# A change to a kernel

A Trainium2 kernel in raw Bass. Each change is traced through the code before it is run; then its result is given, and at the end why.

## The inputs

From the reference program:

~~~python
D_MODEL = 1024
BATCH = 1
SEQ = 256
DEPTH = 2
HEAD_DIM = 64
D_MIX = D_MODEL
NSA_HEADS = (D_MIX // 2) // HEAD_DIM
NSA_KV_HEADS = 2
NSA_GROUP = NSA_HEADS // NSA_KV_HEADS
CMP_LEN = 32
CMP_STRIDE = 16
CMP_HIDDEN = 256
SLC_BLOCK = 64
SLC_TOPK = 16
WINDOW = 512
WIN_BLOCK = 128
SEL_QBLOCK = 64
N_BRANCH = 3
CONV_CH = D_MIX // 4
CONV_K = 31
RET_HEADS = (D_MIX // 4) // HEAD_DIM
RET_CHUNK = 128
ROPE_BASE = 10000.0
D_FF = ((8 * D_MODEL // 3 + 255) // 256) * 256
N_EXPERTS = 8
TOP_K = 2
MOE_BLOCK = 256
NSA_Q_W = NSA_HEADS * HEAD_DIM
NSA_KV_W = NSA_KV_HEADS * HEAD_DIM
NSA_GATE_W = NSA_HEADS * N_BRANCH
RET_W = RET_HEADS * HEAD_DIM
IN_SPLITS = (NSA_Q_W, NSA_KV_W, NSA_KV_W, NSA_KV_W, NSA_KV_W, NSA_KV_W, NSA_KV_W, NSA_GATE_W, 2 * CONV_CH, RET_W, RET_W, RET_W, RET_W)
D_IN = NSA_Q_W + 6 * NSA_KV_W + NSA_GATE_W + 2 * CONV_CH + 4 * RET_W
NEG_INF = -1e30
FORCE_SCORE = 1e9
EPS = 1e-6
kernel_name = 'hybrid_nsa_conformer_retention_moe'
def setup_inputs(seed: int = 0) -> dict:
    key = jax.random.key(seed)
    ks = jax.random.split(key, 20)
    L = DEPTH
    ND = (DEPTH + 1) // 2
    NM = DEPTH // 2
    nrm = lambda k, shape, s: jax.random.normal(k, shape, jnp.float32) * s
    return {
        'x': nrm(ks[0], (BATCH, SEQ, D_MODEL), 1.0),
        'ln_attn': 1.0 + nrm(ks[1], (L, D_MODEL), 0.1),
        'w_in': nrm(ks[2], (L, D_MODEL, D_IN), D_MODEL ** -0.5),
        'cmp_pe': nrm(ks[3], (L, 2, CMP_LEN, HEAD_DIM), 0.1),
        'cmp_w1': nrm(ks[4], (L, 2, CMP_LEN * HEAD_DIM, CMP_HIDDEN), (CMP_LEN * HEAD_DIM) ** -0.5),
        'cmp_w2': nrm(ks[5], (L, 2, CMP_HIDDEN, HEAD_DIM), CMP_HIDDEN ** -0.5),
        'conv_w': nrm(ks[6], (L, CONV_K, CONV_CH), CONV_K ** -0.5),
        'conv_b': nrm(ks[7], (L, CONV_CH), 0.02),
        'conv_ln_g': 1.0 + nrm(ks[8], (L, CONV_CH), 0.1),
        'conv_ln_b': nrm(ks[9], (L, CONV_CH), 0.02),
        'conv_pw': nrm(ks[10], (L, CONV_CH, CONV_CH), CONV_CH ** -0.5),
        'ret_gn': 1.0 + nrm(ks[11], (L, RET_W), 0.1),
        'w_out': nrm(ks[12], (L, D_MIX, D_MODEL), D_MIX ** -0.5),
        'ln_ffn': 1.0 + nrm(ks[13], (L, D_MODEL), 0.1),
        'ffn_w13': nrm(ks[14], (ND, D_MODEL, 2 * D_FF), D_MODEL ** -0.5),
        'ffn_w2': nrm(ks[15], (ND, D_FF, D_MODEL), D_FF ** -0.5),
        'router': nrm(ks[16], (NM, D_MODEL, N_EXPERTS), D_MODEL ** -0.5),
        'moe_w13': nrm(ks[17], (NM, N_EXPERTS, D_MODEL, 2 * D_FF), D_MODEL ** -0.5),
        'moe_w2': nrm(ks[18], (NM, N_EXPERTS, D_FF, D_MODEL), D_FF ** -0.5),
        'ln_final': 1.0 + nrm(ks[19], (D_MODEL,), 0.1),
    }
def setup_inputs(seed=0):
    import zlib
    import numpy as np
    out = dict(_drawn_inputs(seed))
    spreads = {}
    factors = {'conv_ln_b': 3.084}
    for name, (base, spread) in spreads.items():
        noise = np.random.default_rng([zlib.crc32(name.encode()), seed]).standard_normal(out[name].shape)
        drawn = base * np.exp(spread * noise) if base else spread * noise
        out[name] = __import__('jax').numpy.asarray(drawn.astype(out[name].dtype))
    for name, factor in factors.items():
        out[name] = (out[name] * factor).astype(out[name].dtype)
    return out
~~~

## The kernel

This version passes the check below. Parts that the changes do not touch are left out, as marked.

~~~python
from contextlib import ExitStack
import numpy as np
import concourse.bass as bass
from concourse import mybir
F32 = mybir.dt.float32
F32R = mybir.dt.float32r
BF16 = mybir.dt.bfloat16
I32 = mybir.dt.int32
ALU = mybir.AluOpType
ACT = mybir.ActivationFunctionType
AX = mybir.AxisListType
P = 128
D = 1024
T = 256
NT = T // P
KD = D // P
DEPTH = 2
HD = 64
HEADS = 8
HPG = 4
CMP_STRIDE, CMP_LEN, CMP_HID = 16, 32, 256
NBLK = T // CMP_STRIDE - CMP_LEN // CMP_STRIDE + 1
CB = 16
CONV_CH, CONV_K = 256, 31
NC = CONV_CH // P
RET_HEADS = 4
D_FF = 2816
FC = 256
STEPS = D_FF // FC
EXPERTS = 8
SCALE = HD ** -0.5
NEG = -1e30
EPS, LN_EPS = 1e-6, 1e-5
FFN_WORDS = 4832
ARENA = 22330
SLOTS = 3
SLOT = 6144
FFN_ITEM = KD * 2 * FC + (FC // P) * D
MIX_ITEMS = (KD * 768, KD * 768, KD * 536, KD * 768, 16 * CMP_HID + 2 * P, 16 * CMP_HID + 2 * HD + 2 * CONV_CH,
             KD * 512, KD * 512)
MIX_OFF = [sum(MIX_ITEMS[:n]) * P for n in range(len(MIX_ITEMS) + 1)]
MIX_FILLS = [len([m for m in range(len(MIX_ITEMS)) if m % SLOTS == s]) for s in range(SLOTS)]
FFN_FILLS = [len([m for m in range(STEPS) if m % SLOTS == s]) for s in range(SLOTS)]
CONSTS = {}
CONST_COLS = 0
for _name, _n in (("ident", P), ("causal", P), ("cmp_add", NT * CB), ("cmp_keep", NT * CB), ("head_block", HEADS),
                  ("cos", NT * HD), ("sin", NT * HD), ("decay", RET_HEADS * T), ("before", P), ("ones", P),
                  ("slot", NT * P), ("earlier", EXPERTS * EXPERTS)):
    CONSTS[_name] = (CONST_COLS, _n)
    CONST_COLS += _n
PARAMS = {}
PARAM_COLS = 0
for _name, _n in (("ln_attn", KD), ("ln_ffn", KD), ("pe", 2 * 16), ("conv_w", NC * CONV_K), ("conv_b", NC),
                  ("conv_g", NC), ("conv_beta", NC), ("ret_gn", RET_HEADS * HD)):
    PARAMS[_name] = (PARAM_COLS, _n)
    PARAM_COLS += _n
UNITS = [(br, g, i, c, n) for br in range(2) for g in range(2) for i, c, n in ((0, 0, 4), (1, 0, 2), (1, 2, 2))]
CONV_PARTS = 8
MIXER = [
    ("norm", 0), ("q", 0), ("q", 1), ("ks", 0), ("score", 0), ("kcv", 0), ("score", 1), ("probT", 0), ("vsw", 0),
    ("score", 2), ("gl", 0), ("probT", 1), ("pv", 0), ("cg", 0), ("score", 3), ("probT", 2), ("pv", 1), ("ca", 0),
    ("conv", 0), ("score", 4), ("probT", 3), ("pv", 2), ("rqk", 0), ("conv", 1), ("score", 5), ("probT", 4),
    ("pv", 3), ("rqk", 1), ("conv", 2), ("score", 6), ("probT", 5), ("pv", 4), ("hid", 0), ("conv", 3), ("retT", 0),
    ("score", 7), ("probT", 6), ("pv", 5), ("hid", 1), ("conv", 4), ("retT", 1), ("hidT", 0), ("score", 8),
    ("probT", 7), ("pv", 6), ("rvg", 0), ("conv", 5), ("hidT", 1), ("rets", 0), ("rets", 1), ("score", 9),
    ("probT", 8), ("pv", 7), ("cmpkv", 0), ("conv", 6), ("cscore", 0), ("score", 10), ("rvg", 1), ("probT", 9),
    ("pv", 8), ("rets", 2), ("rets", 3), ("score", 11), ("probT", 10), ("pv", 9), ("conv", 7), ("cprobT", 0),
    ("probT", 11), ("pv", 10), ("reto", 0), ("pv", 11), ("cpv", 0), ("cpv", 1), ("attn_sum", 0), ("attn_sum", 1),
    ("convT", 0), ("out", 0), ("retnorm", 0), ("convB", 0), ("out", 1), ("retcat", 0), ("conv_pw", 0),
    ("out_rest", 0), ("out_rest", 1), ("norm", 1)]
PSUM_GROUPS = {"norm": 4, "q": 1, "ks": 1, "score": 1, "kcv": 1, "cg": 1, "ca": 1, "probT": 1, "vsw": 1, "pv": 1,
               "rqk": 1, "rvg": 1, "gl": 1, "hid": 1, "hidT": 1, "cmpkv": 1, "retT": 1, "cscore": 2, "rets": 1, "cprobT": 1,
               "reto": 1, "cpv": 1, "convT": 1, "convB": 1, "attn_sum": 1, "conv_pw": 1, "retcat": 1, "out": 2,
               "conv": 0, "retnorm": 0, "out_rest": 0}
BANKS = 8
SCATTER = ((6, 7), (1, 3))
PIECE = 1024
UP = KD * 2 * FC // PIECE
DOWN = (FC // P) * D // PIECE
PIECES = UP + DOWN
PASS = STEPS * PIECES
LAST_READ = (("ks", 0, 0), ("ca", 0, 0), ("rqk", 1, 0), ("rvg", 1, 0), ("cmpkv", 0, 0), ("conv_pw", 0, 0),
             ("out", 0, 1), ("out", 1, 1))
LAST_STEP = [max(j for j in range(STEPS) if j % SLOTS == s) for s in range(SLOTS)]
LAST_ITEM = [max(m for m in range(len(MIX_ITEMS)) if m % SLOTS == s) for s in range(SLOTS)]
GROUP = {}
_n = 0
for _l in range(DEPTH):
    for _stage, _k in MIXER:
        for _j in range(PSUM_GROUPS[_stage]):
            GROUP[(_l, _stage, _k, _j)] = (_n % BANKS, _n // BANKS + 1)
            _n += 1
def up_at(j, p):
    return p if j == 0 else UP + (j - 1) * PIECES + p
def down_at(j, c):
    return up_at(j + 1, UP if j < STEPS - 1 else 0) + c
def spread(ap, axis, n):
    u = ap.unsqueeze(axis)
    shape = list(u.shape)
    shape[axis] = n
    return u.broadcast_to(shape)
def hybrid_trunk_kernel(nc, x_in, consts_in, params_in, mix_in, ffn_in, moe_in, router_in, final_in, out):
    with ExitStack() as ctx:
        def sb(name, shape, dt=F32):
            return ctx.enter_context(nc.sbuf_tensor(name, shape, dt))
        def sem(name):
            return ctx.enter_context(nc.semaphore(name))
        ps = ctx.enter_context(nc.psum_tensor("ps", [P, BANKS, 512], F32))
        ring = sb("ring", [P, SLOTS, SLOT])
        cst = sb("cst", [P, CONST_COLS])
        par = sb("par", [P, DEPTH, PARAM_COLS])
        router = sb("router", [P, KD, EXPERTS])
        gfin = sb("gfin", [P, D])
        x = sb("x", [P, NT, D])
        xn = sb("xn", [P, NT, D])
        hT_at = nc.sbuf_base
        hT = sb("hT", [P, KD, T])
        stat = sb("stat", [P, 4, NT])
        arena_at = nc.sbuf_base
        arena = sb("arena", [P, ARENA])
        def arena_of():
            at = [0]
            def view(name, shape):
                n = int(np.prod(shape[1:]))
                v = arena[:, at[0]:at[0] + n]
                at[0] += n
                assert at[0] <= ARENA, (name, at[0])
                dims = " ".join(f"a{i}" for i in range(1, len(shape)))
                return v.rearrange(f"p ({dims}) -> p {dims}", **{f"a{i}": shape[i] for i in range(1, len(shape))})
            return view
        mix = arena_of()
        qT = mix("qT", [P, HPG, T])
        kT = mix("kT", [P, 2, 2, T])
        vv = mix("vv", [P, NT, 2, 2, HD])
        gates = mix("gates", [P, NT, HEADS, 3])
        prob = mix("prob", [P, 3, 512])
        probT = mix("probT", [P, 3, 512])
        amax = mix("amax", [P, len(UNITS), HPG])
        nmax = mix("nmax", [P, len(UNITS), HPG])
        asum = mix("asum", [P, len(UNITS), HPG])
        arec = mix("arec", [P, len(UNITS), HPG])
        awgt = mix("awgt", [P, len(UNITS), HPG])
        obr = mix("obr", [P, 3, NT, HEADS, HD])
        catT = mix("catT", [P, KD, T])
        blocks = sb("blocks", [P, 2, 2, 8, 2, CB])
        hid = mix("hid", [P, 2, 2, 2 * CB])
        hidv = mix("hidv", [P, 4, HPG, CB])
        kc = mix("kc", [P, 2 * CB])
        vblk = mix("vblk", [P, HEADS, HD])
        cs = mix("cs", [P, NT, HEADS, CB])
        cs2 = mix("cs2", [P, NT, HEADS, CB])
        cprob = mix("cprob", [P, NT, HEADS, CB])
        cstat = mix("cstat", [P, 4, NT, HEADS])
        cprobT = mix("cprobT", [P, NT, P])
        sig = mix("sig", [P, NC, T])
        hc = sb("hc", [P, NC, CONV_K - 1 + T])
        cacc = mix("cacc", [P, 2, NC, T])
        cln = mix("cln", [P, NT, CONV_CH])
        hrow = cln[0:2 * CB, :, :]
        csq = mix("csq", [P, NT, CONV_CH])
        clst = mix("clst", [P, 5, NT])
        cact = mix("cact", [P, NC, T])
        rqk = mix("rqk", [P, NT, 2 * RET_HEADS, HD])
        rot = mix("rot", [P, 2, 2 * RET_HEADS, HD])
        rT = mix("rT", [P, 4, T])
        rv = mix("rv", [P, NT, RET_HEADS, HD])
        rgate = mix("rgate", [P, NT, RET_HEADS, HD])
        rp0 = mix("rp0", [P, RET_HEADS, T])
        rp1 = mix("rp1", [P, RET_HEADS, P])
        ro = mix("ro", [P, NT, RET_HEADS, HD])
        rsq = rp0[:, 0:2, :].rearrange("p i (h d) -> p i h d", h=RET_HEADS)
        rst = mix("rst", [P, 5, NT, RET_HEADS])
        ffn = arena_of()
        silu = ffn("silu", [P, NT, FC])
        gated = ffn("gated", [P, NT, FC])
        logit = ffn("logit", [P, NT, EXPERTS])
        rcmp = ffn("rcmp", [P, 3, NT, EXPERTS, EXPERTS])
        rwork = ffn("rwork", [P, 4, NT, EXPERTS])
        rmax = ffn("rmax", [P, 2, NT])
        sel = ffn("sel", [P, NT, EXPERTS])
        gate = ffn("gate", [P, NT, EXPERTS])
        rank = ffn("rank", [P, NT, EXPERTS])
        cmx = ffn("cmx", [P, 1])
        over = sb("over", [P, 1], I32)
        identb = sb("identb", [P, P], BF16)
        causalb = sb("causalb", [P, P], BF16)
        at_word = [2 * NT * FC + 544]
        def place(name, shape, dt, words):
            t = nc.alloc_sbuf_tensor_at(name, shape, dt, offset=arena_at + 4 * at_word[0])
            at_word[0] += words
            assert at_word[0] <= FFN_WORDS
            return t
        pick = place("pick", [P, NT, P], BF16, NT * P // 2)
        xb = [nc.alloc_sbuf_tensor_at("xb0", [P, NT, D], BF16, offset=hT_at),
              nc.alloc_sbuf_tensor_at("xb1", [P, NT, D], BF16, offset=hT_at + 2 * NT * D),
              place("xb2", [P, NT, D], BF16, NT * D // 2)]
        yeh, yel = place("yeh", [P, 2, 512], F32R, 1024), place("yel", [P, 2, 512], F32R, 1024)
        split_at = [FFN_WORDS]
        def split(name, shape):
            n = int(np.prod(shape[1:]))
            t = nc.alloc_sbuf_tensor_at(name, shape, F32R, offset=arena_at + 4 * split_at[0])
            split_at[0] += n
            assert split_at[0] <= ARENA
            return t
        wh, wl = split("wh", [P, PIECES, PIECE]), split("wl", [P, PIECES, PIECE])
        hTh, hTl = split("hTh", [P, KD, T]), split("hTl", [P, KD, T])
        gTh, gTl = split("gTh", [P, NT, FC // P, P]), split("gTl", [P, NT, FC // P, P])
        pickT = gTh[:, 1, :, :]
        res = xn
        bank_full = [sem(f"bank_full{b}") for b in range(BANKS)]
        bank_free = [sem(f"bank_free{b}") for b in range(BANKS)]
        slot_full = [sem(f"slot_full{s}") for s in range(SLOTS)]
        down_full = [sem(f"down_full{s}") for s in range(SLOTS)]
        s_in = sem("s_in")
        s_late = sem("s_late")
        s_x = sem("s_x")
        s_ss = sem("s_ss")
        s_ms = sem("s_ms")
        s_root = sem("s_root")
        s_xn = sem("s_xn")
        s_amax = sem("s_amax")
        s_exp = sem("s_exp")
        s_cs2 = sem("s_cs2")
        s_cexp = sem("s_cexp")
        s_cprob = sem("s_cprob")
        s_conv = sem("s_conv")
        s_cvar = sem("s_cvar")
        s_croot = sem("s_croot")
        s_cln = sem("s_cln")
        s_rvar = sem("s_rvar")
        s_rroot = sem("s_rroot")
        s_ret = sem("s_ret")
        s_osum = sem("s_osum")
        v_done = sem("v_done")
        s_zero = sem("s_zero")
        s_hTh = sem("s_hTh")
        s_hTl = sem("s_hTl")
        s_hi = sem("s_hi")
        s_lo = sem("s_lo")
        s_piece = sem("s_piece")
        s_silu = sem("s_silu")
        s_gated = sem("s_gated")
        s_gtp = sem("s_gtp")
        s_gTh = sem("s_gTh")
        s_gTl = sem("s_gTl")
        s_dense = sem("s_dense")
        s_logit = sem("s_logit")
        s_lcopy = sem("s_lcopy")
        s_m1 = sem("s_m1")
        s_rexp = sem("s_rexp")
        s_sel = sem("s_sel")
        s_rankp = sem("s_rankp")
        s_over = sem("s_over")
        s_pick = sem("s_pick")
        s_xb = sem("s_xb")
        s_xr = sem("s_xr")
        s_xb2 = sem("s_xb2")
        s_gather = sem("s_gather")
        s_xeh = sem("s_xeh")
        s_xel = sem("s_xel")
        s_spt = sem("s_spt")
        s_sptc = sem("s_sptc")
        s_yeh = sem("s_yeh")
        s_yel = sem("s_yel")
        s_scat = sem("s_scat")
        s_xadd = sem("s_xadd")
        s_last = sem("s_last")
        s_res = sem("s_res")
        s_out = sem("s_out")
        def const(name, n=None):
            a, w = CONSTS[name]
            return cst[:, a:a + (n or w)]
        def param(l, name):
            a, w = PARAMS[name]
            return par[:, l, a:a + w]
        ident = const("ident")
        INPUTS = 2
        def bank(l, stage, k=0, j=0):
            return ps[:, GROUP[(l, stage, k, j)][0], :]
        def full(eng, l, stage, k=0, j=0):
            b, n = GROUP[(l, stage, k, j)]
            eng.wait_ge(bank_full[b], n)
        def freed(eng, l, stage, k=0, j=0):
            b, n = GROUP[(l, stage, k, j)]
            eng.wait_ge(bank_free[b], n)
        def is_full(ins, l, stage, k=0, j=0):
            ins.then_inc(bank_full[GROUP[(l, stage, k, j)][0]], 1)
        def is_free(ins, l, stage, k=0, j=0):
            ins.then_inc(bank_free[GROUP[(l, stage, k, j)][0]], 1)
        def mix_fill(l, m):
            s = m % SLOTS
            return l * (MIX_FILLS[s] + FFN_FILLS[s]) + m // SLOTS + 1
        def item(m):
            return ring[:, m % SLOTS, 0:MIX_ITEMS[m]]
# ... lines 295 to 301 left out
                def load(j, last_piece, words, landed):
                    s = j % SLOTS
                    if j >= SLOTS:
                        sp.wait_ge(s_lo, q0 + (last_piece(j - SLOTS) + 1))
                    else:
                        full(sp, l, *LAST_READ[LAST_ITEM[s]])
                        if l:
                            sp.wait_ge(s_lo, q0 - PASS + (last_piece(LAST_STEP[s]) + 1))
                    sp.dma_start(ring[:, s, words], src(j)[:, words]).then_inc(landed[s], 16)
# ... lines 311 to 342 left out
        def _(pe):
            def mm(o, lhsT, rhs, first, last):
                return nc.tensor.matmul(o, lhsT, rhs, start=first, stop=last, skip_group_check=True)
            def flip(o, a):
                return nc.tensor.transpose(o, a, ident)
            def begin(l, stage, k=0, j=0):
                b, n = GROUP[(l, stage, k, j)]
                if n > 1:
                    pe.wait_ge(bank_free[b], n - 1)
                return ps[:, b, :]
            def landed(l, m):
                pe.wait_ge(slot_full[m % SLOTS], 16 * mix_fill(l, m))
            def width_major(o, m, width, col):
                w = item(m).rearrange("p (k n) -> p k n", k=KD)
                for k in range(KD):
                    last = mm(o, w[:, k, col:col + P], hT[:, k, :], k == 0, k == KD - 1)
                return last
            def token_major(o, m, i, col, n):
                w = item(m).rearrange("p (k n) -> p k n", k=KD)
                for k in range(KD):
                    last = mm(o, hT[:, k, i * P:(i + 1) * P], w[:, k, col:col + n], k == 0, k == KD - 1)
                return last
            def mixer(l):
                for stage, k in MIXER:
# ... lines 367 to 400 left out
                    elif stage == "rqk":
# ... lines 402 to 405 left out
                        is_full(token_major(o[:, 256:512], 2, k, 280, 256), l, stage, k)
                    elif stage == "rvg":
                        is_full(token_major(begin(l, stage, k), 3, k, 256, 512), l, stage, k)
                    elif stage == "gl":
# ... lines 410 to 412 left out
                        is_full(last, l, stage)
                    elif stage == "score":
                        br, g, i, c0, n = UNITS[k]
                        keys = (i + 1) * P
# ... lines 417 to 427 left out
                        is_full(last, l, stage, k)
                    elif stage == "probT":
                        br, g, i, c0, n = UNITS[k]
                        o = begin(l, stage, k)
# ... lines 432 to 434 left out
                        is_full(last, l, stage, k)
                    elif stage == "pv":
                        br, g, i, c0, n = UNITS[k]
                        o = begin(l, stage, k)
                        freed(pe, l, "probT", k)
                        if k == 0:
                            freed(pe, l, "vsw")
                        for c in range(n):
                            for t in range(i + 1):
                                q = c * (i + 1) + t
                                last = mm(o[:, c * HD:(c + 1) * HD], probT[:, k % 3, q * P:(q + 1) * P],
                                          vv[:, t, br, g, :], t == 0, t == i)
                        is_full(last, l, stage, k)
# ... lines 448 to 457 left out
                    elif stage == "hidT":
# ... lines 459 to 463 left out
                        is_full(last, l, stage, k)
                    elif stage == "cmpkv":
                        o = begin(l, stage)
                        freed(pe, l, "hidT", 0)
# ... lines 468 to 474 left out
                        is_full(last, l, stage)
                    elif stage == "cscore":
                        for g in range(2):
                            o = begin(l, stage, 0, g)
                            if g == 0:
                                freed(pe, l, "cmpkv")
                            lo = g * HD
                            for i in range(NT):
# ... lines 483 to 486 left out
                            is_full(last, l, stage, 0, g)
                    elif stage == "cprobT":
                        o = begin(l, stage)
                        pe.wait_ge(s_cprob, l + 1)
                        for i in range(NT):
                            last = flip(o[:, i * P:(i + 1) * P], cprob[:, i, :, :].rearrange("p h c -> p (h c)"))
                        is_full(last, l, stage)
                    elif stage == "cpv":
                        o = begin(l, stage, k)
                        if k == 0:
                            freed(pe, l, "cprobT")
                        last = mm(o, cprobT[:, k, :], vblk[:].rearrange("p h d -> p (h d)"), True, True)
                        is_full(last, l, stage, k)
                    elif stage == "retT":
# ... lines 501 to 505 left out
                        is_full(last, l, stage, k)
                    elif stage == "rets":
                        b, t = k % 2, k // 2
                        o = begin(l, stage, k)
# ... lines 510 to 516 left out
                        is_full(last, l, stage, k)
                    elif stage == "reto":
                        o = begin(l, stage)
                        for j in range(4):
                            freed(pe, l, "rets", j)
                        freed(pe, l, "rvg", 0)
                        freed(pe, l, "rvg", 1)
                        for h in range(RET_HEADS):
                            mm(o[:, h * HD:(h + 1) * HD], rp0[:, h, 0:P], rv[:, 0, h, :], True, True)
# ... lines 526 to 529 left out
                        is_full(last, l, stage)
                    elif stage == "convT":
                        o = begin(l, stage)
                        pe.wait_ge(s_conv, l + 1)
# ... lines 534 to 537 left out
                        is_full(last, l, stage)
                    elif stage == "convB":
                        o = begin(l, stage)
                        pe.wait_ge(s_cln, l + 1)
# ... lines 542 to 545 left out
                        is_full(last, l, stage)
                    elif stage == "conv_pw":
                        o = begin(l, stage)
                        freed(pe, l, "convB")
                        w = item(5)[:, 16 * CMP_HID + 2 * HD:].rearrange("p (c n) -> p c n", c=NC)
                        for m in range(NC):
# ... lines 552 to 554 left out
                        is_full(last, l, stage)
                    elif stage == "attn_sum":
                        o = begin(l, stage, k)
                        pe.wait_ge(s_osum, l * NT + k + 1)
# ... lines 559 to 561 left out
                        is_full(last, l, stage, k)
                    elif stage == "retcat":
                        o = begin(l, stage)
                        pe.wait_ge(s_ret, l + 1)
# ... lines 566 to 571 left out
                    elif stage == "out":
                        w = item(6 + k).rearrange("p (k n) -> p k n", k=KD)
                        if k == 0:
                            for i in range(NT):
                                freed(pe, l, "attn_sum", i)
                        landed(l, 6 + k)
                        for i in range(NT):
# ... lines 579 to 581 left out
                    elif stage == "out_rest":
                        w = item(6 + k).rearrange("p (k n) -> p k n", k=KD)
                        if k == 0:
                            freed(pe, l, "retcat")
                            freed(pe, l, "conv_pw")
                        for i in range(NT):
                            for c in range(KD // 2, KD):
# ... lines 589 to 591 left out
            def three(o, ah, al, bh, bl, first, final):
                mm(o, ah, bh, first, False)
                mm(o, ah, bl, False, False)
                return mm(o, al, bh, False, final)
            def up(tiles, p, r):
                for i in range(tiles):
                    for h in range(2):
                        k = 2 * p + h
                        w = slice(h * 512, (h + 1) * 512)
                        last = three(ps[:, i, :], hTh[:, k, i * P:(i + 1) * P], hTl[:, k, i * P:(i + 1) * P],
                                     wh[:, r, w], wl[:, r, w], k == 0, k == KD - 1)
                last.then_inc(s_piece, 1)
            def turn(tiles, u):
                for i in range(tiles):
                    pe.wait_ge(s_gated, u + i + 1)
                    for c in range(FC // P):
                        last = flip(ps[:, 2 + i, c * P:(c + 1) * P], gated[:, i, c * P:(c + 1) * P])
                    last.then_inc(s_gtp, 1)
            def down(tiles, q, c, r, first, final):
                pe.wait_ge(s_lo, q + 1)
                for i in range(tiles):
                    for n in range(2):
                        w = slice(n * 512, (n + 1) * 512)
                        last = three(ps[:, 4 + 2 * i + n, :], gTh[:, i, c, :], gTl[:, i, c, :], wh[:, r, w],
                                     wl[:, r, w], first and c == 0, final and c == DOWN - 1)
                last.then_inc(s_piece, 1)
# ... lines 618 to 635 left out
            def steps(tiles, u0, q0, before_sums=None):
                step(tiles, u0, q0, 1, before_sums=before_sums)
                with pe.Fori(0, (STEPS - 2) // SLOTS) as g:
                    for j in range(2, 2 + SLOTS):
                        step(tiles, u0, q0, j, g)
                turn(tiles, u0 + tiles * (STEPS - 1))
            def last_down(tiles, u0, q0):
                pe.wait_ge(s_gTl, u0 + tiles * STEPS)
                for c in range(DOWN):
                    at = down_at(STEPS - 1, c)
                    down(tiles, q0 + at, c, at % PIECES, False, True)
            def dense():
                pe.wait_ge(s_hTl, 4)
                step(NT, 0, 0, 0)
                steps(NT, 0, 0)
                last_down(NT, 0, 0)
            def gather(n):
                pe.wait_ge(s_pick, n + 1)
                for half in range(2):
                    for q in range(4):
                        c = 4 * half + q
                        for i in range(NT):
                            for part in range(3):
                                last = mm(ps[:, 6 + half, q * P:(q + 1) * P], xb[part][:, i, c * P:(c + 1) * P],
                                          pick[:, i, :], i == part == 0, i == NT - 1 and part == 2)
                    last.then_inc(s_gather, 1)
# ... lines 662 to 665 left out
                def pick_turned():
                    pe.wait_ge(s_xadd, 4 * ex + 1)
                    for i in range(NT):
                        last = mm(ps[:, 3, i * P:(i + 1) * P], pick[:, i, :], identb[:], True, True)
                    last.then_inc(s_spt, 1)
# ... lines 671 to 683 left out
            def experts(rnd):
                if rnd:
                    pe.wait_ge(s_xadd, 4 * EXPERTS + 1)
                else:
                    pe.wait_ge(s_xb2, NT)
                gather(rnd * EXPERTS)
                pe.wait_ge(s_xel, 2 * rnd * EXPERTS + 2)
                first = rnd * EXPERTS
                step(1, NT * STEPS + first * STEPS, PASS + first * PASS, 0)
                with pe.Fori(0, EXPERTS - 1) as e:
                    expert(e, rnd, True)
                expert(EXPERTS - 1, rnd, False)
# ... lines 696 to 720 left out
        def _(act):
            A = nc.scalar.activation
            def rms_squares(n):
                for i in range(NT):
                    A(xn[:, i, :], x[:, i, :], ACT.Square, accum_out=stat[:, 0, i:i + 1]).then_inc(s_ss, 1)
                act.wait_ge(s_ms, n + 1)
                A(stat[:, 2, :], stat[:, 1, :], ACT.Sqrt).then_inc(s_root, 1)
            def mixer(l):
                for stage, k in MIXER:
# ... lines 730 to 747 left out
                    elif stage == "vsw":
                        full(act, l, stage)
                        is_free(A(vv[:].rearrange("p i b g d -> p (i b g d)"), bank(l, stage), ACT.Copy), l, stage)
                    elif stage == "rvg":
                        full(act, l, stage, k)
                        o = bank(l, stage, k)
# ... lines 754 to 756 left out
                    elif stage == "gl":
                        full(act, l, stage)
                        is_free(A(gates[:].rearrange("p i h b -> p (i h b)"), bank(l, stage)[:, 0:NT * 24],
                                  ACT.Sigmoid), l, stage)
                    elif stage == "score":
                        br, g, i, c0, n = UNITS[k]
                        keys = (i + 1) * P
                        act.wait_ge(s_amax, l * len(UNITS) + k + 1)
                        if k >= 3:
                            full(act, l, "probT", k - 3)
                        for c in range(n):
                            last = A(prob[:, k % 3, c * keys:(c + 1) * keys],
# ... lines 769 to 772 left out
                        is_free(act.nop(), l, stage, k)
                    elif stage == "probT":
                        if k >= 3:
                            full(act, l, "pv", k - 3)
                        full(act, l, stage, k)
                        is_free(A(probT[:, k % 3, :], bank(l, stage, k), ACT.Copy), l, stage, k)
                    elif stage == "hid":
                        full(act, l, stage, k)
                        is_free(A(hrow[:, k, :], bank(l, stage, k)[0:2 * CB, 0:CMP_HID], ACT.Silu), l, stage, k)
                    elif stage == "hidT":
# ... lines 783 to 788 left out
                        is_free(ins, l, stage, k)
                    elif stage == "cscore":
                        act.wait_ge(s_cs2, l + 1)
                        A(cs[:], cs2[:], ACT.Exp).then_inc(s_cexp, 1)
                    elif stage == "cprobT":
                        full(act, l, stage)
                        is_free(A(cprobT[:], bank(l, stage)[:, 0:T].rearrange("p (i q) -> p i q", i=NT), ACT.Copy),
                                l, stage)
                    elif stage == "cpv":
                        full(act, l, stage, k)
                        is_free(A(obr[:, 2, k, :, :].rearrange("p h d -> p (h d)"), bank(l, stage, k), ACT.Copy),
                                l, stage, k)
                    elif stage == "retT":
                        full(act, l, stage, k)
                        is_free(A(rT[:, :, k * P:(k + 1) * P], bank(l, stage, k).rearrange("p (q t) -> p q t", q=4),
                                  ACT.Copy), l, stage, k)
                    elif stage == "convT":
                        act.wait_ge(s_cvar, l + 1)
                        A(clst[:, 3, :], clst[:, 2, :], ACT.Sqrt).then_inc(s_croot, 1)
                    elif stage == "retnorm":
                        act.wait_ge(s_rvar, l + 1)
                        A(rst[:, 3, :, :], rst[:, 2, :, :], ACT.Sqrt).then_inc(s_rroot, 1)
                    elif stage == "convB":
                        full(act, l, stage)
                        g, b = param(l, "conv_g"), param(l, "conv_beta")
# ... lines 814 to 816 left out
                        is_free(last, l, stage)
                    elif stage == "attn_sum":
                        full(act, l, stage, k)
                        is_free(A(catT[:, 0:4, k * P:(k + 1) * P],
                                  bank(l, stage, k).rearrange("p (q t) -> p q t", q=4), ACT.Copy), l, stage, k)
                    elif stage in ("conv_pw", "retcat"):
                        full(act, l, stage)
                        m = 4 if stage == "conv_pw" else 6
                        is_free(A(catT[:, m:m + 2, :], bank(l, stage).rearrange("p (q t) -> p q t", q=2), ACT.Copy),
                                l, stage)
            def hi(q, r, raw):
                if not isinstance(q, int) or q >= PIECES:
                    act.wait_ge(s_piece, q - (PIECES - 1))
                A(wh[:, r, :], raw, ACT.Copy).then_inc(s_hi, 1)
            def ups(q0, up0, j, parts, g=0):
                s = j % SLOTS
                if 0 in parts:
                    act.wait_ge(slot_full[s], 16 * (up0[s] + (j // SLOTS + 1) + g))
                for p in parts:
                    hi(q0 + up_at(j, p) + g * (SLOTS * PIECES), up_at(j, p) % PIECES,
                       ring[:, s, p * PIECE:(p + 1) * PIECE])
            def turned(tiles, u0, j, g=0):
                for i in range(tiles):
                    act.wait_ge(s_gtp, u0 + (j * tiles + i + 1) + g * (SLOTS * tiles))
                    A(gTh[:, i, :, :], ps[:, 2 + i, 0:FC].rearrange("p (c t) -> p c t", c=DOWN), ACT.Copy)\
                        .then_inc(s_gTh, 1)
            def steps(tiles, u0, q0, up0, down0, before_last=None):
                def downs(j, g):
                    s = j % SLOTS
                    act.wait_ge(down_full[s], 16 * (down0[s] + (j // SLOTS + 1) + g))
                    for c in range(DOWN):
                        hi(q0 + down_at(j, c) + g * (SLOTS * PIECES), down_at(j, c) % PIECES,
                           ring[:, s, (UP + c) * PIECE:(UP + c + 1) * PIECE])
                def hidden(j, g):
                    for i in range(tiles):
                        act.wait_ge(s_piece, q0 + (up_at(j, UP - 1) + 1) + g * (SLOTS * PIECES))
                        A(silu[:, i, :], ps[:, i, 0:FC], ACT.Silu).then_inc(s_silu, 1)
                def step(j, g):
                    hidden(j - 1, g)
                    ups(q0, up0, j, range(UP // 2, UP), g)
                    turned(tiles, u0, j - 1, g)
                    downs(j - 1, g)
# ... lines 859 to 867 left out
            def dense():
                ups(0, MIX_FILLS, 0, range(UP))
                for q in range(4):
                    i, half = divmod(q, 2)
                    freed(act, 0, "norm", 1, q)
                    z = (slice(None), slice(4 * half, 4 * half + 4), slice(i * P, (i + 1) * P))
                    A(hTh[z], hT[z], ACT.Copy).then_inc(s_hTh, 1)
                ups(0, MIX_FILLS, 1, range(UP // 2))
                steps(NT, 0, 0, MIX_FILLS, [0] * SLOTS)
                turned(NT, 0, STEPS - 1)
            def fills(ex):
                return ([mix_fill(1, LAST_ITEM[s]) + FFN_FILLS[s] * ex for s in range(SLOTS)],
                        [FFN_FILLS[s] * (ex + 1) for s in range(SLOTS)])
            def picked(n):
                for half in range(2):
                    act.wait_ge(s_gather, 2 * n + (half + 1))
                    for q in range(4):
                        c = 4 * half + q
                        last = A(hTh[:, c, 0:P], ps[:, 6 + half, q * P:(q + 1) * P], ACT.Copy,
                                 scale=param(1, "ln_ffn")[:, c:c + 1])
                    last.then_inc(s_xeh, 1)
# ... lines 889 to 892 left out
                def pick_turned():
                    act.wait_ge(s_spt, ex + 1)
                    A(pickT, ps[:, 3, 0:T].rearrange("p (i t) -> p i t", i=NT), ACT.Copy).then_inc(s_sptc, 1)
# ... lines 896 to 906 left out
            def experts(rnd):
                first = rnd * EXPERTS
                q0 = PASS + first * PASS
                if rnd:
                    ups(q0, fills(first)[0], 0, range(UP))
                picked(first)
                ups(q0, fills(first)[0], 1, range(UP // 2))
                with act.Fori(0, EXPERTS - 1) as e:
                    expert(e, rnd, True)
                expert(EXPERTS - 1, rnd, False)
# ... lines 917 to 936 left out
        def _(dve):
            V = nc.vector
            made = [0]
            def link(ins):
                made[0] += 1
                ins.then_inc(v_done, 1)
                dve.wait_ge(v_done, made[0])
# ... lines 944 to 974 left out
            def mixer(l):
# ... lines 976 to 978 left out
                for stage, k in MIXER:
# ... lines 980 to 1013 left out
                    elif stage == "ca":
# ... lines 1015 to 1018 left out
                        freed(dve, l, "ca")
                    elif stage == "conv":
                        conv_part(l, k)
                    elif stage == "score":
                        br, g, i, c0, n = UNITS[k]
                        full(dve, l, stage, k)
# ... lines 1025 to 1027 left out
                        V.tensor_scalar(nmax[:, k, 0:n], amax[:, k, 0:n], -SCALE, None, ALU.mult)\
                            .then_inc(s_amax, 1)
                    elif stage == "pv":
                        br, g, i, c0, n = UNITS[k]
                        dve.wait_ge(s_exp, l * len(UNITS) + k + 1)
# ... lines 1033 to 1042 left out
                    elif stage == "rqk":
# ... lines 1044 to 1054 left out
                        freed(dve, l, stage, k)
                    elif stage == "cmpkv":
                        full(dve, l, stage)
                        o = bank(l, stage)
                        V.tensor_copy(kc[:], o[:, 0:2 * CB])
                        is_free(V.tensor_tensor(vblk[:], spread(o[:, HD:2 * HD], 1, HEADS),
                                                spread(const("head_block"), 2, HD), ALU.mult), l, stage)
                    elif stage == "cscore":
                        add = const("cmp_add").rearrange("p (i c) -> p i c", i=NT)
                        keep = const("cmp_keep").rearrange("p (i c) -> p i c", i=NT)
# ... lines 1065 to 1086 left out
                        V.tensor_tensor(cprob[:].rearrange("p i h c -> p (i h) c"),
                                        cs2[:].rearrange("p i h c -> p (i h) c"), spread(st[:, 3, :], 2, CB),
                                        ALU.mult).then_inc(s_cprob, 1)
                    elif stage == "rets":
                        b, t = k % 2, k // 2
                        full(dve, l, stage, k)
# ... lines 1093 to 1095 left out
                        is_free(V.tensor_tensor(dst, bank(l, stage, k)[:, 0:2 * n].rearrange("p (u t) -> p u t", u=2),
                                                dec, ALU.mult), l, stage, k)
                    elif stage == "reto":
                        full(dve, l, stage)
                        o = bank(l, stage).rearrange("p (i h d) -> p i h d", i=NT, h=RET_HEADS)
                        is_free(V.tensor_copy(ro[:], o), l, stage)
                        freed(dve, l, stage)
                    elif stage == "retnorm":
                        r3 = ro[:].rearrange("p i h d -> p (i h) d")
                        q3 = rsq.rearrange("p i h d -> p (i h) d")
# ... lines 1106 to 1113 left out
                        gn = param(l, "ret_gn").rearrange("p (h d) -> p h d", h=RET_HEADS)
                        freed(dve, l, "rvg", 0)
                        freed(dve, l, "rvg", 1)
                        for i in range(NT):
                            last = V.tensor_tensor(rsq[:, i, :, :], rgate[:, i, :, :], gn, ALU.mult)
# ... lines 1119 to 1121 left out
                        V.tensor_tensor(r3, r3, q3, ALU.mult).then_inc(s_ret, 1)
                    elif stage == "convT":
                        full(dve, l, stage)
                        link(V.tensor_reduce(clst[:, 0, :], bank(l, stage).rearrange("p (i c) -> p i c", i=NT), AX.X,
# ... lines 1126 to 1136 left out
                        V.tensor_tensor(cln[:], cln[:], spread(clst[:, 4, :], 2, CONV_CH), ALU.mult)\
                            .then_inc(s_cln, 1)
                    elif stage == "attn_sum":
                        freed(dve, l, "cpv", k)
                        for u in (1, 2, 4, 5, 7, 8, 10, 11) if k else (0, 3, 6, 9):
                            freed(dve, l, "pv", u)
                        link(V.tensor_tensor(obr[:, 1, k, :, :], obr[:, 1, k, :, :], obr[:, 2, k, :, :], ALU.add))
                        V.tensor_tensor(obr[:, 0, k, :, :], obr[:, 0, k, :, :], obr[:, 1, k, :, :], ALU.add)\
# ... lines 1145 to 1150 left out
            def lo(q, r, raw):
                dve.wait_ge(s_hi, q + 1)
                V.tensor_tensor(wl[:, r, :], raw, wh[:, r, :].bitcast(F32), ALU.subtract).then_inc(s_lo, 1)
            def ups(q0, j, parts, g=0):
                for p in parts:
                    lo(q0 + up_at(j, p) + g * (SLOTS * PIECES), up_at(j, p) % PIECES,
                       ring[:, j % SLOTS, p * PIECE:(p + 1) * PIECE])
            def turned(tiles, u0, j, g=0):
                for i in range(tiles):
                    dve.wait_ge(s_gTh, u0 + (j * tiles + i + 1) + g * (SLOTS * tiles))
                    V.tensor_tensor(gTl[:, i, :, :], ps[:, 2 + i, 0:FC].rearrange("p (c t) -> p c t", c=DOWN),
                                    gTh[:, i, :, :].bitcast(F32), ALU.subtract).then_inc(s_gTl, 1)
            def steps(tiles, u0, q0, before_last=None):
                def downs(j, g):
                    for c in range(DOWN):
                        lo(q0 + down_at(j, c) + g * (SLOTS * PIECES), down_at(j, c) % PIECES,
                           ring[:, j % SLOTS, (UP + c) * PIECE:(UP + c + 1) * PIECE])
                def hidden(j, g):
                    for i in range(tiles):
                        dve.wait_ge(s_silu, u0 + (j * tiles + i + 1) + g * (SLOTS * tiles))
                        V.tensor_tensor(gated[:, i, :], ps[:, i, FC:2 * FC], silu[:, i, :], ALU.mult)\
                            .then_inc(s_gated, 1)
                def step(j, g):
                    hidden(j - 1, g)
                    ups(q0, j, range(UP // 2, UP), g)
                    turned(tiles, u0, j - 1, g)
                    downs(j - 1, g)
# ... lines 1178 to 1240 left out
            def picks(rnd, e):
                slots = const("slot").rearrange("p (r s) -> p r s", r=NT)[:, rnd, :]
                for i in range(NT):
                    last = V.tensor_scalar(pick[:, i, :], slots, rank[:, i, bass.ds(e, 1)], sel[:, i, bass.ds(e, 1)],
                                           ALU.is_equal, ALU.mult)
                last.then_inc(s_pick, 1)
            def picked(n):
                for half in range(2):
                    dve.wait_ge(s_xeh, 2 * n + (half + 1))
                    for q in range(4):
                        c = 4 * half + q
                        last = V.scalar_tensor_tensor(
                            out=hTl[:, c, 0:P], in0=ps[:, 6 + half, q * P:(q + 1) * P],
                            scalar=param(1, "ln_ffn")[:, c:c + 1], in1=hTh[:, c, 0:P].bitcast(F32),
                            op0=ALU.mult, op1=ALU.subtract)
                    last.then_inc(s_xel, 1)
# ... lines 1257 to 1260 left out
                def next_pick():
                    dve.wait_ge(s_spt, ex + 1)
                    picks(rnd, e + 1)
# ... lines 1264 to 1308 left out
        def _(pool):
            pass
def _constants():
    c = np.zeros((P, CONST_COLS), np.float32)
    def put(name, v):
        a, n = CONSTS[name]
        c[:, a:a + n] = np.asarray(v, np.float32).reshape(P, n)
# ... lines 1316 to 1338 left out
def _by_partition(w, k):
    return w.reshape(k, P, -1).transpose(1, 0, 2)
def _layout(a):
# ... lines 1342 to 1344 left out
    kc, vc, ks, vs, kw, vw = (at(512 + n * 128, 128) for n in range(6))
    gl, conv = at(1280, 24), at(1304, 512)
    rq, rk, rv, rg = (at(1816 + n * 256, 256) for n in range(4))
    cols = [np.concatenate(q + [ks, kw]), np.concatenate([kc, vc, conv]), np.concatenate([vs, vw, gl, rk]),
            np.concatenate([rq, rv, rg])]
    mix, params = [], []
    for l in range(DEPTH):
        parts = [_by_partition(f["w_in"][l][:, c], KD) for c in cols]
        w1 = [_by_partition(f["cmp_w1"][l, v], 16) for v in range(2)]
        w2 = [_by_partition(f["cmp_w2"][l, v], 2) for v in range(2)]
        pw = _by_partition(f["conv_pw"][l], NC)
        flat = lambda *z: np.concatenate([y.reshape(P, -1) for y in z], axis=1)
        parts.append(flat(w1[0], np.concatenate([w2[0], w2[0]], axis=2)))
# ... lines 1358 to 1367 left out
    def ffn(w13, w2):
        n = w13.shape[0]
        up = w13.reshape(n, KD, P, 2, STEPS, FC).transpose(0, 4, 2, 1, 3, 5).reshape(n, STEPS, P, -1)
        down = w2.reshape(n, STEPS, FC // P, P, D).transpose(0, 1, 3, 2, 4).reshape(n, STEPS, P, -1)
        return np.concatenate([up, down], axis=3).reshape(n * STEPS, P, FFN_ITEM)
# ... lines 1373 to 1378 left out
_ORDER = ["x_in", "consts_in", "params_in", "mix_in", "ffn_in", "moe_in", "router_in", "final_in"]
def kernel(**inputs):
    import concourse.bacc as _bacc
    from concourse.bass_utils import run_bass_kernel_spmd as _run
    nc = _bacc.Bacc("TRN2", target_bir_lowering=False, num_devices=1)
    arrays = _layout(inputs)
    args = [nc.dram_tensor(n, arrays[n].shape, F32, kind="ExternalInput").ap() for n in _ORDER]
    args.append(nc.dram_tensor("out_0", (T, D), F32, kind="ExternalOutput").ap())
    hybrid_trunk_kernel(nc, *args)
    r = _run(nc, [arrays], core_ids=[0])
    return r.results[0]["out_0"].reshape(1, T, D)
~~~

## The check

Each version is built for the chip and then run in the instruction-level simulator with its race detector on. The run must end, and the outputs must be finite and agree with the reference within bounds. A version can fail by a data race, a semaphore race, a deadlock, NaN or inf, wrong values, a read of memory that it has not written, or a refusal by the build. The simulator fills memory that was never written with NaN and refuses most reads of bytes that still belong to an earlier tile.

## Change 1, to the kernel above

~~~diff
--- before.py
+++ after.py
@@ -63,10 +63,10 @@
     ("pv", 3), ("rqk", 1), ("conv", 2), ("score", 6), ("probT", 5), ("pv", 4), ("hid", 0), ("conv", 3), ("retT", 0),
     ("score", 7), ("probT", 6), ("pv", 5), ("hid", 1), ("conv", 4), ("retT", 1), ("hidT", 0), ("score", 8),
     ("probT", 7), ("pv", 6), ("rvg", 0), ("conv", 5), ("hidT", 1), ("rets", 0), ("rets", 1), ("score", 9),
-    ("probT", 8), ("pv", 7), ("cmpkv", 0), ("conv", 6), ("cscore", 0), ("score", 10), ("rvg", 1), ("probT", 9),
+    ("probT", 8), ("pv", 7), ("cmpkv", 0), ("score", 10), ("conv", 6), ("rvg", 1), ("cscore", 0), ("probT", 9),
     ("pv", 8), ("rets", 2), ("rets", 3), ("score", 11), ("probT", 10), ("pv", 9), ("conv", 7), ("cprobT", 0),
-    ("probT", 11), ("pv", 10), ("reto", 0), ("pv", 11), ("cpv", 0), ("cpv", 1), ("attn_sum", 0), ("attn_sum", 1),
-    ("convT", 0), ("out", 0), ("retnorm", 0), ("convB", 0), ("out", 1), ("retcat", 0), ("conv_pw", 0),
+    ("probT", 11), ("pv", 10), ("pv", 11), ("cpv", 0), ("cpv", 1), ("attn_sum", 0), ("attn_sum", 1), ("reto", 0),
+    ("out", 0), ("convT", 0), ("retnorm", 0), ("out", 1), ("convB", 0), ("retcat", 0), ("conv_pw", 0),
     ("out_rest", 0), ("out_rest", 1), ("norm", 1)]
 PSUM_GROUPS = {"norm": 4, "q": 1, "ks": 1, "score": 1, "kcv": 1, "cg": 1, "ca": 1, "probT": 1, "vsw": 1, "pv": 1,
                "rqk": 1, "rvg": 1, "gl": 1, "hid": 1, "hidT": 1, "cmpkv": 1, "retT": 1, "cscore": 2, "rets": 1, "cprobT": 1,
~~~

### Trace

1. Hunk 1, the only hunk, reorders `MIXER`, which PE, ACT and DVE all walk and from which `GROUP` deals PSUM banks.
   - Line one: cmpkv, conv 6, cscore, score 10, rvg 1 becomes cmpkv, score 10, conv 6, rvg 1, cscore. It touches banks, `prob`, `kc`, `cs2`, `rv` and the ring slots.
   - Lines two and three: `reto` moves behind both attn_sums, `out 0` goes before `convT`, `out 1` before `convB`. It touches `ro`, `rp0`/`rsq`, `cln`, `catT` and the banks held open by `out`.

2. Banks. No stage is added or removed, so a layer still has 83 groups. Counting layer 0: cmpkv is group 50 (bank 2), score 10 is 51 (bank 3), rvg 1 is 52 (4), cscore 53 and 54 (5, 6), probT 9 is 55 (7). From pv 8 at 56 numbering is as before until pv 11 at 65 (bank 1), formerly reto's index 65 with pv 11 at 66. Then cpv 66, 67; attn_sum 68, 69 (4, 5); reto 70 (6); out 0 71, 72 (7, 0); convT 73 (1); out 1 74, 75 (2, 3); convB 76 (4); retcat 77 (5); conv_pw 78 (6); norm 1 79 to 82 (7, 0, 1, 2).

3. Does any group land in a bank that `out` keeps open until `out_rest`? From 71 to 78 there are exactly eight groups on eight different banks. The first reuse is norm at 79, on bank 7, and its stage follows both `out_rest` stages. So no `start` matmul clears a partial sum's bits; the margin is zero groups, but it suffices.

4. Could PE block in `begin` on a free that comes from a later stage? Group 61 (pv 9, bank 5) needs cscore's 53; 62 (cprobT) needs 54; 59 (score 11) needs 51. Those frees belong to earlier stages. conv_pw at 78 needs reto at 70, freed by `is_free(V.tensor_copy(ro[:], o), ...)`. convB at 76 needs attn_sum 0, freed by ACT. Layer 1 shifts each bank by 83 mod 8 = 3, with the same distances.

5. score 10 now precedes cscore. ACT needs `full(act, l, "probT", k - 3)`, that is probT 7, earlier on PE; `prob` slot 10 % 3 = 1 was last read by that very stage. probT 9, pv 8, score 11 keep their order. cscore waits `freed(pe, l, "cmpkv")` for `kc`, and ACT's `s_cs2` wait is answered by DVE in the same stage, whose preceding DVE stage is still conv 6.

6. Ring slots. Item 6 replaces item 3 after `("rvg", 1, 0)`, still the last rvg and after both rqk. Item 7 replaces item 4 after cmpkv. On the ring, `out 1` going ahead of convB asks only `landed(l, 7)`, which convB does not feed. No cycle through SP.

7. reto's delay on DVE. attn_sum reads `obr`; it waits for `freed(dve, l, "pv", u)` and cpv by name, so it did not lean on the self-wait in reto. retnorm reads `ro`: `freed(dve, l, stage)` in reto is still ahead of it. The Trainium skill's Vector page warns that program order does not make a same-engine read after write safe; that wait is what supplies the order. `rsq` overlays `rp0`, which PE reads in reto; DVE has already passed `full(dve, l, "reto")`.

8. Is `catT` complete when `out 0` starts before convT? `out` with k == 0 waits `freed` on both attn_sums, which fill `catT[:, 0:4]`. Chunks from `range(KD // 2, KD)` are read only in `out_rest`, behind freed retcat and conv_pw. Lines 579 to 581 are left out, but `out` itself depends on no conv stage.

9. Cross waits late in the layer. ACT: convT (`s_cvar`), retnorm (`s_rvar`), convB. DVE: convT with `s_croot`, then retnorm. The relative order is unchanged on both. PE convB needs `s_cln` from DVE convT, and PE issued convT earlier. `cln` overlays `hrow`; DVE writes `cln` after `full` on convT, later on PE than hidT, and the tensor engine page has matmuls completing in program order.

10. The feed-forward part uses literal banks. Layer 0 leaves banks 3 to 6 to out 1, convB, retcat and conv_pw. DVE reads out 1 before producing `s_hTl`; PE itself waited for freed convB, retcat and conv_pw. Layer 1 leaves banks 6, 7, 0, 1 to the same four, read before norm 1. The norm banks have not moved, so `SCATTER` meets the same norm groups. `routing`'s own waits are left out.

11. Weighing: no fault was found. The riskiest access is norm group 79 on bank 7, which out 0 holds; stage order plus `pe.wait_ge(bank_free[b], n - 1)` closes it. The forecast is a pass.

Verdict before the run: it passes the check (chance of passing: 92 in 100).

### Result

The version passed the check.

## Why change 1 passed

A near version deadlocked:

~~~text
DeadlockException: Deadlock detected!
simulate(): machine quiescent with 18 timeline(s) still parked — deadlock:
  core 0 I-1187: parked on SemWait { wait: SyncWait { sync_type: semaphore, id: 114, ant_name: Some("bank_free6"), wait_mode: sem_ge_imm, wait_value: Some(9), wait_reg: None }, receive_overhead_ns: 12 }
  core 0 I-4119: parked on SemWait { wait: SyncWait { sync_type: semaphore, id: 106, ant_name: Some("bank_full6"), wait_mode: sem_ge_imm, wait_value: Some(10), wait_reg: None }, receive_overhead_ns: 8 }
[cut]
~~~

From that version to this one:

~~~diff
--- before.py
+++ after.py
@@ -64,8 +64,8 @@
     ("score", 7), ("probT", 6), ("pv", 5), ("hid", 1), ("conv", 4), ("retT", 1), ("hidT", 0), ("score", 8),
     ("probT", 7), ("pv", 6), ("rvg", 0), ("conv", 5), ("hidT", 1), ("rets", 0), ("rets", 1), ("score", 9),
-    ("probT", 8), ("pv", 7), ("cmpkv", 0), ("score", 10), ("cscore", 0), ("conv", 6), ("rvg", 1), ("probT", 9),
-    ("pv", 8), ("rets", 2), ("rets", 3), ("score", 11), ("probT", 10), ("pv", 9), ("cprobT", 0), ("conv", 7),
-    ("probT", 11), ("pv", 10), ("pv", 11), ("cpv", 0), ("cpv", 1), ("attn_sum", 0), ("attn_sum", 1), ("out", 0),
-    ("reto", 0), ("convT", 0), ("retnorm", 0), ("out", 1), ("convB", 0), ("retcat", 0), ("conv_pw", 0),
+    ("probT", 8), ("pv", 7), ("cmpkv", 0), ("score", 10), ("conv", 6), ("rvg", 1), ("cscore", 0), ("probT", 9),
+    ("pv", 8), ("rets", 2), ("rets", 3), ("score", 11), ("probT", 10), ("pv", 9), ("conv", 7), ("cprobT", 0),
+    ("probT", 11), ("pv", 10), ("pv", 11), ("cpv", 0), ("cpv", 1), ("attn_sum", 0), ("attn_sum", 1), ("reto", 0),
+    ("out", 0), ("convT", 0), ("retnorm", 0), ("out", 1), ("convB", 0), ("retcat", 0), ("conv_pw", 0),
     ("out_rest", 0), ("out_rest", 1), ("norm", 1)]
 PSUM_GROUPS = {"norm": 4, "q": 1, "ks": 1, "score": 1, "kcv": 1, "cg": 1, "ca": 1, "probT": 1, "vsw": 1, "pv": 1,
~~~

The tight place is the bank deal around `out`. Its accumulators stay open from `("out", 0)` until `out_rest`, so `conv_pw`, the last group before `out_rest`, must not land on a bank that `out` still holds.

Here layer 0 puts `reto` on group 70 (bank 6), `out 0` on 71 and 72, and `conv_pw` on 78 (bank 6). Groups 71 to 78 are eight groups on eight banks. In `begin`, `pe.wait_ge(bank_free[b], n - 1)` makes `conv_pw` wait for `reto`'s free, which DVE gives early. Bank 7 is dealt again only at group 79, `norm 1`, after both `out_rest` stages.

The near version put `out 0` before `reto`, giving `out 0` groups 70 and 71. Nine groups then ran from 70 to 78, and `conv_pw` needed the bank still open for `out 0`. Its `n` is 78 // 8 + 1 = 10, so it waited for `bank_free6` to reach 9, which the message shows; the paired wait for `bank_full6` at 10 is likely ACT's `full` for `conv_pw`. The free follows `out_rest`, which PE issues after `conv_pw`. The rule comes from the code and the message. `("reto", 0)` ahead of `("out", 0)` keeps it.

On a chip. No chip run of this version is shown, and a pass in the simulator leaves that open.

The trace in hindsight. The forecast was right. Step 3 decided it: it counted eight groups, 71 to 78, on eight banks, and called the margin zero, which the near version's run confirms at nine groups. Step 4 added that `conv_pw` at 78 needs the bank of `reto` at 70. The consequence named in step 3, cleared accumulation bits, would be preceded by the hang in `begin`. The drain of `out` in step 10 rests on left-out lines, as does part of the loading in step 6; the pass settles both for the simulator.

To carry over. When stages are reordered in a list that deals PSUM banks round-robin, count the groups from the first accumulator left open to the last group issued before it is closed; more than the number of banks makes the issuing engine wait on itself.
